# GpSimd head staging: Q, K and V gathered into one tile, with the V split reading from that tile

A Trainium2 kernel in raw Bass, reviewed for correctness before it was run.

## The reference

~~~python
import math
import jax, jax.numpy as jnp
from jax import lax
import numpy as np
D_MODEL = 2048
BATCH = 1
SEQ = 256
DEPTH = 1
DIFF_V_DIM = 128
DIFF_QK_DIM = 64
DIFF_WIDTH = D_MODEL // 2
DIFF_HEADS = DIFF_WIDTH // DIFF_V_DIM
FOX_HEAD_DIM = 128
FOX_WIDTH = D_MODEL // 2
FOX_HEADS = FOX_WIDTH // FOX_HEAD_DIM
ROPE_THETA = 500000.0
ROPE_DIM = DIFF_QK_DIM // 4
BLOCK_Q = 128
EPS = 1e-6
SPLIT_SIZES = (
    DIFF_HEADS * 2 * DIFF_QK_DIM,
    DIFF_HEADS * 2 * DIFF_QK_DIM,
    DIFF_WIDTH,
    DIFF_WIDTH,
    FOX_WIDTH,
    FOX_WIDTH,
    FOX_WIDTH,
    FOX_WIDTH,
    FOX_HEADS,
    D_MODEL,
    D_MODEL,
)
N_IN = sum(SPLIT_SIZES)
kernel_name = "hybrid_diffattn_fox_gated_block"
def rmsnorm(x, g):
    xf = x.astype(jnp.float32)
    y = xf * lax.rsqrt(jnp.mean(xf * xf, axis=-1, keepdims=True) + EPS)
    return (y * g.astype(jnp.float32)).astype(x.dtype)
def partial_rope(x, pos):
    half = ROPE_DIM // 2
    inv = ROPE_THETA ** (-jnp.arange(half, dtype=jnp.float32) * 2.0 / ROPE_DIM)
    ang = pos.astype(jnp.float32)[:, None] * inv[None, :]
    shape = (1, pos.shape[0]) + (1,) * (x.ndim - 3) + (half,)
    cos = jnp.cos(ang).reshape(shape).astype(x.dtype)
    sin = jnp.sin(ang).reshape(shape).astype(x.dtype)
    x1 = x[..., :half]
    x2 = x[..., half:ROPE_DIM]
    return jnp.concatenate([x1 * cos - x2 * sin, x2 * cos + x1 * sin, x[..., ROPE_DIM:]], axis=-1)
def causal_mask(q0, kend):
    qpos = jnp.arange(q0, q0 + BLOCK_Q)
    kpos = jnp.arange(kend)
    return qpos[:, None] >= kpos[None, :]
def diff_attention(q, k, v, lam):
    S = q.shape[1]
    scale = DIFF_QK_DIM ** -0.5
    outs = []
    for i in range(S // BLOCK_Q):
        q0, q1 = i * BLOCK_Q, (i + 1) * BLOCK_Q
        s = jnp.einsum('bqhmd,bkhmd->bhmqk', q[:, q0:q1], k[:, :q1]).astype(jnp.float32) * scale
        s = jnp.where(causal_mask(q0, q1), s, -jnp.inf)
        p = jax.nn.softmax(s, axis=-1)
        a = p[:, :, 0] - lam * p[:, :, 1]
        outs.append(jnp.einsum('bhqk,bkhd->bqhd', a.astype(v.dtype), v[:, :q1]))
    return jnp.concatenate(outs, axis=1)
def forgetting_attention(q, k, v, log_f):
    S = q.shape[1]
    scale = FOX_HEAD_DIM ** -0.5
    c = jnp.cumsum(log_f, axis=1).transpose(0, 2, 1)
    outs = []
    for i in range(S // BLOCK_Q):
        q0, q1 = i * BLOCK_Q, (i + 1) * BLOCK_Q
        s = jnp.einsum('bqhd,bkhd->bhqk', q[:, q0:q1], k[:, :q1]).astype(jnp.float32) * scale
        s = s + (c[:, :, q0:q1, None] - c[:, :, None, :q1])
        s = jnp.where(causal_mask(q0, q1), s, -jnp.inf)
        p = jax.nn.softmax(s, axis=-1)
        outs.append(jnp.einsum('bhqk,bkhd->bqhd', p.astype(v.dtype), v[:, :q1]))
    return jnp.concatenate(outs, axis=1)
def hybrid_mixer(h, w_in, lq1, lk1, lq2, lk2, g_subln, b_f, w_proj_a, w_proj_b, w_out, layer_idx):
    B, S, _ = h.shape
    pos = jnp.arange(S)
    z = jnp.einsum('bsd,dn->bsn', h, w_in)
    idx = np.cumsum(np.array(SPLIT_SIZES))[:-1].tolist()
    qa, ka, va, ga, qb, kb, vb, gb, fl, ma, mb = jnp.split(z, idx, axis=-1)
    qa = partial_rope(qa.reshape(B, S, DIFF_HEADS, 2, DIFF_QK_DIM), pos)
    ka = partial_rope(ka.reshape(B, S, DIFF_HEADS, 2, DIFF_QK_DIM), pos)
    va = va.reshape(B, S, DIFF_HEADS, DIFF_V_DIM)
    lam_init = 0.8 - 0.6 * math.exp(-0.3 * layer_idx)
    lam = (jnp.exp(jnp.sum(lq1.astype(jnp.float32) * lk1.astype(jnp.float32)))
           - jnp.exp(jnp.sum(lq2.astype(jnp.float32) * lk2.astype(jnp.float32))) + lam_init)
    oa = diff_attention(qa, ka, va, lam)
    oa = rmsnorm(oa, g_subln) * (1.0 - lam_init)
    oa = oa.reshape(B, S, DIFF_WIDTH) * jax.nn.silu(ga)
    ya = jnp.einsum('bsw,wd->bsd', oa, w_proj_a)
    log_f = jax.nn.log_sigmoid((fl + b_f).astype(jnp.float32))
    ob = forgetting_attention(qb.reshape(B, S, FOX_HEADS, FOX_HEAD_DIM),
                              kb.reshape(B, S, FOX_HEADS, FOX_HEAD_DIM),
                              vb.reshape(B, S, FOX_HEADS, FOX_HEAD_DIM), log_f)
    ob = ob.reshape(B, S, FOX_WIDTH) * jax.nn.silu(gb)
    yb = jnp.einsum('bsw,wd->bsd', ob, w_proj_b)
    m = jax.nn.sigmoid(ma) * ya + jax.nn.sigmoid(mb) * yb
    return jnp.einsum('bsd,de->bse', m, w_out)
def setup_inputs(seed: int = 0) -> dict:
    key = jax.random.key(seed)
    ks = jax.random.split(key, 14)
    f32 = jnp.float32
    x = jax.random.normal(ks[0], (BATCH, SEQ, D_MODEL), f32)
    g_norm = 1.0 + 0.02 * jax.random.normal(ks[1], (DEPTH, D_MODEL), f32)
    w_in = jax.random.normal(ks[2], (DEPTH, D_MODEL, N_IN), f32) * D_MODEL ** -0.5
    lambda_q1 = 0.1 * jax.random.normal(ks[3], (DEPTH, DIFF_QK_DIM), f32)
    lambda_k1 = 0.1 * jax.random.normal(ks[4], (DEPTH, DIFF_QK_DIM), f32)
    lambda_q2 = 0.1 * jax.random.normal(ks[5], (DEPTH, DIFF_QK_DIM), f32)
    lambda_k2 = 0.1 * jax.random.normal(ks[6], (DEPTH, DIFF_QK_DIM), f32)
    g_subln = 1.0 + 0.02 * jax.random.normal(ks[7], (DEPTH, DIFF_V_DIM), f32)
    b_forget = jax.random.uniform(ks[8], (DEPTH, FOX_HEADS), f32, minval=1.0, maxval=4.0)
    w_proj_a = jax.random.normal(ks[9], (DEPTH, DIFF_WIDTH, D_MODEL), f32) * DIFF_WIDTH ** -0.5
    w_proj_b = jax.random.normal(ks[10], (DEPTH, FOX_WIDTH, D_MODEL), f32) * FOX_WIDTH ** -0.5
    w_out = jax.random.normal(ks[11], (DEPTH, D_MODEL, D_MODEL), f32) * D_MODEL ** -0.5
    g_final = 1.0 + 0.02 * jax.random.normal(ks[12], (D_MODEL,), f32)
    return {"x": x, "g_norm": g_norm, "w_in": w_in,
            "lambda_q1": lambda_q1, "lambda_k1": lambda_k1,
            "lambda_q2": lambda_q2, "lambda_k2": lambda_k2,
            "g_subln": g_subln, "b_forget": b_forget,
            "w_proj_a": w_proj_a, "w_proj_b": w_proj_b, "w_out": w_out,
            "g_final": g_final}
def reference(x, g_norm, w_in, lambda_q1, lambda_k1, lambda_q2, lambda_k2, g_subln,
              b_forget, w_proj_a, w_proj_b, w_out, g_final):
    for l in range(DEPTH):
        h = rmsnorm(x, g_norm[l])
        x = x + hybrid_mixer(h, w_in[l], lambda_q1[l], lambda_k1[l], lambda_q2[l], lambda_k2[l],
                             g_subln[l], b_forget[l], w_proj_a[l], w_proj_b[l], w_out[l], l)
    return rmsnorm(x, g_final)
_drawn_inputs = setup_inputs
def setup_inputs(seed=0):
    import zlib
    import numpy as np
    out = dict(_drawn_inputs(seed))
    spreads = {}
    factors = {'g_norm': 4.816,
     'lambda_q1': 8.0,
     'lambda_k1': 5.904,
     'lambda_q2': 8.0,
     'lambda_k2': 2.718,
     'g_subln': 8.0,
     'g_final': 2.903}
    for name, (base, spread) in spreads.items():
        noise = np.random.default_rng([zlib.crc32(name.encode()), seed]).standard_normal(out[name].shape)
        drawn = base * np.exp(spread * noise) if base else spread * noise
        out[name] = __import__('jax').numpy.asarray(drawn.astype(out[name].dtype))
    for name, factor in factors.items():
        out[name] = (out[name] * factor).astype(out[name].dtype)
    return out
~~~

## The kernel before

This version passed the check below.

Parts that the change does not touch are left out, as marked.

~~~python
import math
import numpy as np
import concourse.bass as bass
from concourse import mybir
from contextlib import ExitStack
P = 128
D_MODEL = 2048
SEQ = 256
M_TILES = SEQ // P
KT = D_MODEL // P
HEADS = 8
HD = 128
QK = 64
WIDTH = 1024
ROPE_HALF = 8
EPS = 1e-6
NEG = -3.0e38
LAM_INIT = 0.8 - 0.6 * math.exp(-0.3 * 0)
CHUNK = 512
RING = 4
TILES = 8
SPLIT_AHEAD = 4
DIFF_COL = 0
FOX_COL = 4 * WIDTH
FL_COL = 8 * WIDTH
MERGE_COL = FL_COL + HEADS
Q_OFF, K_OFF, V_OFF, G_OFF = 0, WIDTH, 2 * WIDTH, 3 * WIDTH
C_ZERO, C_MASK, C_TRI, C_COS, C_SIN, C_SEL, C_ALL = 0, P, 2 * P, 3 * P, 3 * P + 16, 3 * P + 32, 3 * P + 40
def build(nc, x, g_norm, w_in, lq1, lk1, lq2, lk2, g_subln, b_forget, w_a, w_b, w_out, g_final,
# ... lines 30 to 32 left out
    ALU = mybir.AluOpType
    ACT = mybir.ActivationFunctionType
    AX = mybir.AxisListType
    ds = bass.ds
    w_in_v = w_in[0].rearrange("(k p) n -> p k n", p=P)
    w_a_v = w_a[0].rearrange("(k p) n -> p k n", p=P)
# ... lines 39 to 42 left out
    c_rows_dram = nc.dram_tensor("c_rows_dram", [HEADS, SEQ], fp32, kind="Internal").ap()
    ctx = ExitStack()
    with ctx:
        def sb(name, shape, dt=fp32):
            return ctx.enter_context(nc.sbuf_tensor(name, shape, dt))
        def bank(name):
            return ctx.enter_context(nc.psum_tensor(name, [P, 512], fp32))
        def sem(name):
            return ctx.enter_context(nc.semaphore(name))
# ... lines 52 to 54 left out
        hT_hi = sb("hT_hi", [P, KT, SEQ], fp32r)
        hT_lo = sb("hT_lo", [P, KT, SEQ], fp32r)
        fox_z = sb("fox_z", [P, M_TILES, 4 * WIDTH])
        diff_z = sb("diff_z", [P, M_TILES, 4 * WIDTH])
        oT_hi = sb("oT_hi", [P, 2 * HEADS, SEQ], fp32r)
        oT_lo = sb("oT_lo", [P, 2 * HEADS, SEQ], fp32r)
        rows = sb("rows", [P, HEADS * SEQ])
        ident = sb("ident", [P, P])
        consts = sb("consts", [P, C_ALL])
        g_col = sb("g_col", [P, KT])
        o_scale = sb("o_scale", [P, 2])
        b_row = sb("b_row", [P, HEADS])
        lam_dot = sb("lam_dot", [P, 2])
        lam_exp = sb("lam_exp", [P, 2])
        neg_lam = sb("neg_lam", [P, 1])
        ssq = sb("ssq", [P, M_TILES])
        ms = sb("ms", [P, M_TILES])
        neg_half = sb("neg_half", [P, M_TILES])
        rstd = sb("rstd", [P, M_TILES])
        fl = sb("fl", [P, M_TILES, HEADS])
        fl_abs = sb("fl_abs", [P, M_TILES, HEADS])
        log_f = sb("log_f", [P, M_TILES, HEADS])
        c_nat = sb("c_nat", [P, M_TILES, HEADS])
        c_neg = sb("c_neg", [HEADS, SEQ])
        qk_nat = sb("qk_nat", [P, M_TILES, 2, HD])
        qkT_hi = sb("qkT_hi", [P, 2, SEQ], fp32r)
        qkT_lo = sb("qkT_lo", [P, 2, SEQ], fp32r)
        v_hi = sb("v_hi", [P, M_TILES, HD], fp32r)
        v_lo = sb("v_lo", [P, M_TILES, HD], fp32r)
        bias = sb("bias", [P, 3 * P])
        probs = sb("probs", [P, 2, 3 * P])
        wait_slot = sb("wait_slot", [P, 1])
        pool_wait_slot = sb("pool_wait_slot", [P, 1])
        row_max = sb("row_max", [P, 4])
        neg_max = sb("neg_max", [P, 4])
        sums = sb("sums", [P, 4])
        inv = sb("inv", [P, 4])
        pT_hi = sb("pT_hi", [P, 3 * P], fp32r)
        pT_lo = sb("pT_lo", [P, 3 * P], fp32r)
        gate_tanh = sb("gate_tanh", [P, M_TILES, HD])
        gate = sb("gate", [P, M_TILES, HD])
        og = sb("og", [P, M_TILES, HD])
        o_ssq = sb("o_ssq", [P, M_TILES])
        o_ms = sb("o_ms", [P, M_TILES])
        o_rstd = sb("o_rstd", [P, M_TILES])
        y_ssq = sb("y_ssq", [P, M_TILES, 4])
        y_part = sb("y_part", [P, M_TILES])
        last_hi = oT_hi[:].rearrange("p (t a) n -> p t (a n)", t=4).rearrange("p t (k n) -> p t k n", k=2)
        last_lo = oT_lo[:].rearrange("p (t a) n -> p t (a n)", t=4).rearrange("p t (k n) -> p t k n", k=2)
        early = diff_z[:, 1, :]
        wfl = early[:, 0:P].rearrange("p (k h) -> p k h", k=KT)
        lam_in = early[:, P:P + 4 * QK].rearrange("p (i d) -> p i d", i=4)
        lam_tmp = early[:, 3 * P:4 * P].rearrange("p (i d) -> p i d", i=2)
        ones = early[:, 4 * P:5 * P]
        gn_rows = early[0:KT, 5 * P:6 * P]
        flT = early[0:2 * HEADS, 6 * P:6 * P + SEQ]
        wfl_parts = qkT_hi[:].rearrange("p i n -> p (i n)")[:, 0:KT * 2 * HEADS + P - 2 * HEADS]
# ... lines 112 to 117 left out
        sum_parts = consts[0:2 * HEADS, C_SEL:C_SEL + HEADS]
        x_sb = diff_z[:, 0, :].rearrange("p (m n) -> p m n", m=M_TILES)
        y_sb = diff_z[:, 1, :].rearrange("p (m n) -> p m n", m=M_TILES)
        m_a = diff_z[:, 1, 0:2 * CHUNK].rearrange("p (m n) -> p m n", m=M_TILES)
        m_b = diff_z[:, 1, 2 * CHUNK:4 * CHUNK].rearrange("p (m n) -> p m n", m=M_TILES)
        rope_t = fox_z[:, 0, 0:4 * 4 * HEADS * ROPE_HALF].rearrange("p (i b c) -> p i b c", i=4, c=ROPE_HALF)
        yg = fox_z[:, 0, :].rearrange("p (m n) -> p m n", m=M_TILES)
        square_out = fox_z[:, 1, :].rearrange("p (m n) -> p m n", m=M_TILES)
        Z = [bank(f"Z{i}") for i in range(4)]
        A, B, C, Dk = bank("A"), bank("B"), bank("C"), bank("Dk")
        T_BANKS = [A, B, C, Dk]
        SMALL = 16 * 7
        raw_loaded = [sem(f"raw_loaded{i}") for i in range(RING)]
        hi_ready, lo_ready, w_used = sem("hi_ready"), sem("lo_ready"), sem("w_used")
        evac = [sem("evac0"), sem("evac1")]
        x_loaded = [sem(f"x_loaded{i}") for i in range(TILES)]
        ident_ready, gn_loaded, small_loaded = sem("ident_ready"), sem("gn_loaded"), sem("small_loaded")
        wfl_loaded = sem("wfl_loaded")
        gT_done, g_col_ready = sem("gT_done"), sem("g_col_ready")
        xT_done, xh_ready, xl_ready = sem("xT_done"), sem("xh_ready"), sem("xl_ready")
        x_squared, ms_ready, rstd_ready = sem("x_squared"), sem("ms_ready"), sem("rstd_ready")
        pool_const = sem("pool_const")
        wfl_hi_ready, wfl_ready = sem("wfl_hi_ready"), sem("wfl_ready")
        flT_done, flT_ready = sem("flT_done"), sem("flT_ready")
        fl_done, fl_ready, softplus_ready, log_f_ready = sem("fl_done"), sem("fl_ready"), sem("softplus_ready"), sem("log_f_ready")
        c_done, c_nat_ready, cT_done, c_neg_ready = sem("c_done"), sem("c_nat_ready"), sem("cT_done"), sem("c_neg_ready")
        c_stored, rows_loaded = sem("c_stored"), sem("rows_loaded")
        lam_dots, lam_exps, lam_ready = sem("lam_dots"), sem("lam_exps"), sem("lam_ready")
        act_step, dve_step, pool_step = sem("act_step"), sem("dve_step"), sem("pool_step")
        scale_ready, tanh_ready = sem("scale_ready"), sem("tanh_ready")
        qk_ready, bias_ready = sem("qk_ready"), sem("bias_ready")
        v_hi_ready, v_ready = sem("v_hi_ready"), sem("v_ready")
        qkT_done, qkT_hi_ready, qkT_ready = sem("qkT_done"), sem("qkT_hi_ready"), sem("qkT_ready")
        scores_done, max_ready, exp_done, probs_ready = sem("scores_done"), sem("max_ready"), sem("exp_done"), sem("probs_ready")
        pT_done, pT_hi_ready, pT_ready, o_done = sem("pT_done"), sem("pT_hi_ready"), sem("pT_ready"), sem("o_done")
        o_ms_ready = sem("o_ms_ready")
        o_squared, o_rstd_ready, og_ready = sem("o_squared"), sem("o_rstd_ready"), sem("og_ready")
        oT_done, oT_hi_ready, oT_lo_ready = sem("oT_done"), sem("oT_hi_ready"), sem("oT_lo_ready")
        merge_tanh, m_ready, mT_done = sem("merge_tanh"), sem("m_ready"), sem("mT_done")
        mT_hi_ready, mT_lo_ready = sem("mT_hi_ready"), sem("mT_lo_ready")
        xres_loaded, gf_loaded = sem("xres_loaded"), sem("gf_loaded")
        y_squared, yg_ready = sem("y_squared"), sem("yg_ready")
        y_ms_ready, y_rstd_ready = sem("y_ms_ready"), sem("y_rstd_ready")
        out_ready, out_stored = [sem("out_ready0"), sem("out_ready1")], sem("out_stored")
        block = ctx.enter_context(nc.Block())
        @block.sync
        def _(sp):
            def load(c, j, src):
                if not (isinstance(c, int) and 8 * c + j < RING):
                    sp.wait_ge(lo_ready, 8 * c + (j - RING + 1))
                sp.dma_start(w_raw[:, j % RING], src).then_inc(raw_loaded[j % RING], 16)
            for j in range(TILES):
                sp.dma_start(x_sb[:, :, 2 * j * P:(2 * j + 2) * P], x_v[:, :, 2 * j * P:(2 * j + 2) * P]).then_inc(x_loaded[j], 16)
                load(0, j, w_in_v[:, 2 * j:2 * j + 2, FOX_COL:FOX_COL + CHUNK])
            with sp.Fori(1, 8) as c:
                for j in range(TILES):
                    load(c, j, w_in_v[:, 2 * j:2 * j + 2, ds(c * CHUNK + FOX_COL, CHUNK)])
            with sp.Fori(8, 16) as c:
                for j in range(TILES):
                    load(c, j, w_in_v[:, 2 * j:2 * j + 2, ds(c * CHUNK + (DIFF_COL - 8 * CHUNK), CHUNK)])
            with sp.Fori(16, 24) as c:
                for j in range(TILES):
                    load(c, j, w_in_v[:, 2 * j:2 * j + 2, ds(c * CHUNK + (MERGE_COL - 16 * CHUNK), CHUNK)])
            with sp.Fori(24, 28) as c:
                for j in range(TILES):
                    w = w_a_v if j < 4 else w_b_v
                    k = 2 * (j % 4)
                    load(c, j, w[:, k:k + 2, ds(c * CHUNK - 24 * CHUNK, CHUNK)])
            sp.wait_ge(oT_done, 2 * HEADS)
            sp.dma_start(x_sb, x_v).then_inc(xres_loaded, 16)
            sp.dma_start(rows[:], g_final.rearrange("(a n) -> a n", a=1).to_broadcast([P, D_MODEL])).then_inc(gf_loaded, 16)
            with sp.Fori(28, 32) as c:
                for j in range(TILES):
                    load(c, j, w_out_v[:, 2 * j:2 * j + 2, ds(c * CHUNK - 28 * CHUNK, CHUNK)])
            for m in range(M_TILES):
                sp.wait_ge(out_ready[1], m + 1)
# ... lines 194 to 196 left out
        def _(pe):
# ... lines 198 to 201 left out
            def tile(c, j, pair, stat_hi, stat_lo, k0, first, last):
                pe.wait_ge(hi_ready, 8 * c + (j + 1))
                pe.wait_ge(lo_ready, 8 * c + (j + 1))
                for kk in range(2):
                    for m in range(M_TILES):
                        tok = slice(m * P, (m + 1) * P)
                        mm = split_product(Z[2 * pair + m][:], stat_hi[:, k0 + kk, tok], stat_lo[:, k0 + kk, tok],
                                           w_hi[:, j % RING, kk], w_lo[:, j % RING, kk], first and kk == 0, last and kk == 1)
                mm.then_inc(w_used, 1)
            def banks_free(fill):
                pe.wait_ge(evac[0], fill - 1)
                pe.wait_ge(evac[1], fill - 1)
            def z_tile(c, j, pair):
                tile(c, j, pair, hT_hi, hT_lo, 2 * j, j == 0, j == TILES - 1)
            def x_transposes(j):
                pe.wait_ge(x_loaded[j], 16)
                if j == 3:
                    pe.wait_ge(g_col_ready, 1)
                if j >= 4:
                    pe.wait_ge(xl_ready, j - 3)
                for kk in range(2):
                    for m in range(M_TILES):
                        k = 2 * j + kk
                        mm = pe.transpose(T_BANKS[j % 4][:, (2 * kk + m) * P:(2 * kk + m + 1) * P],
                                          x_sb[:, m, k * P:(k + 1) * P], ident[:])
                mm.then_inc(xT_done, 1)
            def head_transposes(g):
                pe.wait_ge(qk_ready, g + 1)
                for i in range(2):
                    for m in range(M_TILES):
                        mm = pe.transpose(A[:, (2 * i + m) * P:(2 * i + m + 1) * P], qk_nat[:, m, i, :], ident[:])
                mm.then_inc(qkT_done, 1)
            def scores(g, maps):
                pe.wait_ge(qkT_ready, g + 1)
                for i in range(maps):
                    part = slice(0, P) if maps == 1 else slice(i * QK, (i + 1) * QK)
                    for q, keys, cols in ((slice(0, P), slice(0, P), slice(0, P)),
                                          (slice(P, 2 * P), slice(0, 2 * P), slice(P, 3 * P))):
                        mm = split_product((B, C)[i][:, cols], qkT_hi[part, 0, q], qkT_lo[part, 0, q],
                                           qkT_hi[part, 1, keys], qkT_lo[part, 1, keys], True, True)
                mm.then_inc(scores_done, 1)
            def prob_transposes(ready, count):
                pe.wait_ge(ready, count)
                for b in range(3):
                    mm = pe.transpose(Dk[:, b * P:(b + 1) * P], probs[:, 0, b * P:(b + 1) * P], ident[:])
                mm.then_inc(pT_done, 1)
            def values(g):
                pe.wait_ge(v_ready, g + 1)
                pe.wait_ge(pT_ready, g + 1)
                for b, (q, k) in enumerate(((0, 0), (1, 0), (1, 1))):
                    cols = slice(b * P, (b + 1) * P)
                    mm = split_product(A[:, q * P:(q + 1) * P], pT_hi[:, cols], pT_lo[:, cols],
                                       v_hi[:, k, :], v_lo[:, k, :], b < 2, b != 1)
                mm.then_inc(o_done, 1)
            def gated_transposes(g):
                pe.wait_ge(og_ready, g + 1)
                for m in range(M_TILES):
                    mm = pe.transpose(Dk[:, m * P:(m + 1) * P], og[:, m, :], ident[:])
                mm.then_inc(oT_done, 1)
            def merged_transposes(n):
                pe.wait_ge(m_ready, n + 1)
                for i in range(4):
                    for m in range(M_TILES):
                        mm = pe.transpose((A, B)[i // 2][:, (2 * (i % 2) + m) * P:(2 * (i % 2) + m + 1) * P],
                                          m_a[:, m, i * P:(i + 1) * P], ident[:])
                mm.then_inc(mT_done, 1)
            pe.wait_ge(ident_ready, 2)
            pe.wait_ge(gn_loaded, 16)
            pe.matmul(Dk[:, 0:KT], gn_rows, ident[0:KT, 0:KT], start=True, stop=True).then_inc(gT_done, 1)
            x_transposes(0)
            x_transposes(1)
# ... lines 273 to 279 left out
            for k in range(KT):
                for n, part in enumerate((hT_hi, hT_lo)):
                    mm = pe.matmul(A[:, 0:SEQ], wfl_parts[:, 2 * HEADS * k:2 * HEADS * k + P], part[:, k, :],
                                   start=(k == 0 and n == 0), stop=(k == KT - 1 and n == 1))
            mm.then_inc(flT_done, 1)
            for j in range(TILES):
                z_tile(1, j, 1)
                if j == 0:
                    pe.wait_ge(flT_ready, 1)
                    pe.wait_ge(small_loaded, SMALL)
                    for m in range(M_TILES):
                        mm = pe.matmul(B[:, m * HEADS:(m + 1) * HEADS], flT[:, m * P:(m + 1) * P], sum_parts, start=True, stop=True)
                    mm.then_inc(fl_done, 1)
                if j == 2:
                    pe.wait_ge(log_f_ready, 1)
# ... lines 295 to 298 left out
                if j == 4:
                    pe.wait_ge(c_nat_ready, 1)
                    for m in range(M_TILES):
                        mm = pe.matmul(C[0:HEADS, m * P:(m + 1) * P], c_nat[:, m, :], ident[:], start=True, stop=True)
                    mm.then_inc(cT_done, 1)
            with pe.Fori(1, 4) as i:
                for half in range(2):
# ... lines 306 to 363 left out
            for m in range(M_TILES):
                tok = slice(m * P, (m + 1) * P)
                for j in range(TILES):
# ... lines 367 to 370 left out
                    for kk in range(2):
                        k = 2 * j + kk
                        mm = split_product(Z[2 + m][:], hT_hi[:, k, tok], hT_lo[:, k, tok], hi[:, kk], lo[:, kk],
                                           k == 0, k == KT - 1)
                mm.then_inc(w_used, 1)
        @block.scalar
        def _(act):
# ... lines 378 to 381 left out
            def evacuate(c, half, z, col):
                act.wait_ge(w_used, 8 * c + 8)
                act.activation(z[:, 0, ds(col, CHUNK)], Z[2 * half][:], ACT.Copy, scale=rstd[:, 0:1]).then_inc(evac[0], 1)
            def x_part(j):
                act.wait_ge(xT_done, j + 1)
# ... lines 387 to 407 left out
            act.wait_ge(rstd_ready, 1)
            evacuate(0, 0, fox_z, 0)
            for j in range(TILES):
                if j == 0:
# ... lines 412 to 420 left out
                split(1, j)
            evacuate(1, 1, fox_z, CHUNK)
            with act.Fori(1, 4) as i:
                for half in range(2):
                    c = 2 * i + half
                    for j in range(TILES):
                        split(c, j)
                    evacuate(c, half, fox_z, c * CHUNK)
            def qkT_hi_part(g, q_scale):
                act.wait_ge(qkT_done, g + 1)
                if q_scale is None:
                    act.activation(qkT_hi[:].rearrange("p i n -> p (i n)"), A[:], ACT.Copy).then_inc(qkT_hi_ready, 1)
                else:
# ... lines 434 to 438 left out
            def tanh(z, h, n):
                act.wait_ge(evac[0], n)
                act.wait_ge(evac[1], n)
                act.activation(gate_tanh[:], z[:, :, ds(h * HD + G_OFF, HD)], ACT.Tanh, scale=0.5).then_inc(tanh_ready, 1)
            def exps(g, maps, scale):
                act.wait_ge(max_ready, g + 1)
# ... lines 445 to 451 left out
            def gated_hi(g, branch):
                act.wait_ge(oT_done, g + 1)
                act.activation(oT_hi[:, ds(g, 1), :], Dk[:, 0:SEQ].rearrange("p (a n) -> p a n", a=1), ACT.Copy,
                               scale=o_scale[:, branch:branch + 1]).then_inc(oT_hi_ready, 1)
            act.wait_ge(scale_ready, 2)
            with act.Fori(4, 8) as i:
                for half in range(2):
                    c = 2 * i + half
                    for j in range(TILES):
                        if j == 0:
                            qkT_hi_part(c - 8, HD ** -0.5)
                        if j == 4:
                            pT_hi_part(c - 8)
# ... lines 465 to 539 left out
        def _(dve):
# ... lines 541 to 579 left out
            dve.wait_ge(rstd_ready, 1)
            evacuate(0, 0, fox_z, 0)
            for j in range(TILES):
                if j == 0:
# ... lines 584 to 597 left out
                if j == 4:
                    dve.wait_ge(cT_done, 1)
                    dve.tensor_scalar(c_neg[:], C[0:HEADS, 0:SEQ], -1.0, None, ALU.mult).then_inc(c_neg_ready, 1)
                if j == 5:
                    for i in range(2):
                        dve.tensor_tensor_reduce(lam_tmp[:, i], lam_in[:, 2 * i, :], lam_in[:, 2 * i + 1, :], 1.0, 0.0,
                                                 ALU.mult, ALU.add, lam_dot[:, i:i + 1]).then_inc(lam_dots, 1)
                if j == 7:
                    dve.wait_ge(lam_exps, 1)
                    chained(dve.tensor_tensor(neg_lam[:], lam_exp[:, 1:2], lam_exp[:, 0:1], ALU.subtract))
                    dve.tensor_scalar(neg_lam[:], neg_lam[:], -LAM_INIT, None, ALU.add).then_inc(lam_ready, 1)
                    dve.tensor_scalar(o_scale[:, 1:2], o_scale[:, 1:2], 0.5 * (1.0 - LAM_INIT), None, ALU.mult).then_inc(scale_ready, 1)
                split(1, j)
            evacuate(1, 1, fox_z, CHUNK)
            with dve.Fori(1, 4) as i:
                for half in range(2):
                    c = 2 * i + half
                    for j in range(TILES):
                        split(c, j)
                    evacuate(c, half, fox_z, c * CHUNK)
            def masked_max(S, i, add0, add1):
                if i == 0:
# ... lines 620 to 624 left out
            def qkT_lo_part(g, q_scale):
                dve.wait_ge(qkT_hi_ready, g + 1)
                if q_scale is None:
                    dve.tensor_tensor(qkT_lo[:].rearrange("p i n -> p (i n)"), A[:],
                                      qkT_hi[:].rearrange("p i n -> p (i n)").bitcast(fp32), ALU.subtract).then_inc(qkT_ready, 1)
# ... lines 630 to 637 left out
            def gate_product(z, h, g):
                dve.wait_ge(tanh_ready, g + 1)
                dve.scalar_tensor_tensor(gate[:], gate_tanh[:], 1.0, z[:, :, ds(h * HD + G_OFF, HD)],
                                         ALU.add, ALU.mult).then_inc(dve_step, 1)
            def gated_lo(g, branch):
                dve.wait_ge(oT_hi_ready, g + 1)
                dve.scalar_tensor_tensor(oT_lo[:, ds(g, 1), :], Dk[:, 0:SEQ].rearrange("p (a n) -> p a n", a=1),
                                         o_scale[:, branch:branch + 1], oT_hi[:, ds(g, 1), :].bitcast(fp32),
                                         ALU.mult, ALU.subtract).then_inc(oT_lo_ready, 1)
            s0 = step[0]
            with dve.Fori(4, 8) as i:
                for half in range(2):
                    c = 2 * i + half
                    steps = 3 * c + (s0 - 24)
                    for j in range(TILES):
                        if j == 0:
                            qkT_lo_part(c - 8, HD ** -0.5)
                        if j == 1:
                            dve.wait_ge(scores_done, c - 7)
                            dve.wait_ge(bias_ready, 2 * c - 14)
                            masked_max(B, 0, bias[:, 0:P], bias[:, P:3 * P])
                            dve.wait_ge(dve_step, steps + 2)
                            dve.tensor_scalar(neg_max[:, 0:2], row_max[:, 0:2], -1.0, None, ALU.mult).then_inc(max_ready, 1)
                        if j == 3:
                            dve.wait_ge(exp_done, c - 7)
                            dve.reciprocal(inv[:, 0:2], sums[:, 0:2])
                            gate_product(fox_z, c - 8, c - 8)
                        if j == 4:
                            pT_lo_part(c - 8)
# ... lines 667 to 675 left out
                        split(c, j)
                    evacuate(c, half, diff_z, c * CHUNK - 8 * CHUNK)
            s1 = s0 + 3 * HEADS
            with dve.Fori(8, 12) as i:
                for half in range(2):
                    c = 2 * i + half
                    steps = 9 * c + (s1 - 144)
                    for j in range(TILES):
                        if j == 0:
                            qkT_lo_part(c - 8, None)
                        if j == 1:
                            dve.wait_ge(scores_done, c - 7)
                            for mp, S in enumerate((B, C)):
                                masked_max(S, mp, mask, zero_mask)
                            dve.wait_ge(dve_step, steps + 4)
                            dve.tensor_scalar(neg_max[:], row_max[:], -(QK ** -0.5), None, ALU.mult).then_inc(max_ready, 1)
                        if j == 2:
                            dve.wait_ge(exp_done, c - 7)
                            dve.reciprocal(inv[:], sums[:]).then_inc(dve_step, 1)
                            dve.wait_ge(dve_step, steps + 5)
                            dve.tensor_scalar(inv[:, 2:4], inv[:, 2:4], neg_lam[:, 0:1], None, ALU.mult).then_inc(dve_step, 1)
                            dve.wait_ge(dve_step, steps + 6)
                            for m, sl in enumerate((slice(0, P), slice(P, 3 * P))):
                                dve.tensor_scalar(probs[:, 1, sl], probs[:, 1, sl], inv[:, 2 + m:3 + m], None,
                                                  ALU.mult).then_inc(dve_step, 1)
                            dve.wait_ge(dve_step, steps + 8)
# ... lines 702 to 705 left out
                        if j == 3:
                            gate_product(diff_z, c - 16, c - 8)
                        if j == 4:
                            pT_lo_part(c - 8)
                        if j == 5:
                            dve.wait_ge(o_squared, c - 15)
                            dve.tensor_scalar(o_ms[:], o_ssq[:], 1.0 / HD, EPS, ALU.mult, ALU.add).then_inc(o_ms_ready, 1)
                        if j == 6:
                            dve.wait_ge(o_rstd_ready, c - 15)
# ... lines 715 to 721 left out
                        split(c, j)
                    evacuate(c, half, fox_z, c * CHUNK - 16 * CHUNK)
            def merged_lo(n):
                for b in range(2):
                    dve.wait_ge(mT_hi_ready, 2 * n + (b + 1))
                    dve.scalar_tensor_tensor(hT_lo[:, ds(4 * n + 2 * b, 2), :], (A, B)[b][:].rearrange("p (a n) -> p a n", a=2),
                                             0.5, hT_hi[:, ds(4 * n + 2 * b, 2), :].bitcast(fp32),
                                             ALU.mult, ALU.subtract).then_inc(mT_lo_ready, 1)
            def gate_branch(n, branch, dst):
                dve.wait_ge(w_used, 8 * n + (8 * 24 + 4 + 4 * branch))
                dve.wait_ge(merge_tanh, 2 * n + (1 + branch))
                for m in range(M_TILES):
                    dve.scalar_tensor_tensor(dst[:, m, :], fox_z[:, m, ds(n * CHUNK + branch * D_MODEL, CHUNK)], 1.0,
                                             Z[2 * branch + m][:], ALU.add, ALU.mult).then_inc(evac[m], 1)
            def projection(n):
# ... lines 737 to 772 left out
            for m in range(M_TILES):
# ... lines 774 to 780 left out
                dve.wait_ge(yg_ready, 6)
                dve.tensor_scalar(yg[:, m, 2 * CHUNK:3 * CHUNK], yg[:, m, 2 * CHUNK:3 * CHUNK], rstd[:, m:m + 1], None, ALU.mult)
                dve.scalar_tensor_tensor(yg[:, m, 3 * CHUNK:], y_sb[:, m, 3 * CHUNK:], rstd[:, m:m + 1], rows[:, 3 * CHUNK:],
                                         ALU.mult, ALU.mult).then_inc(out_ready[1], 1)
        @block.gpsimd
        def _(pool):
            step = [0]
            def chained(ins):
                step[0] += 1
                ins.then_inc(pool_step, 1)
                pool.wait_ge(pool_step, step[0])
            pool.memset(ident[:], 0.0).then_inc(ident_ready, 1)
            pool.wait_ge(ident_ready, 1)
            pool.affine_select(out=ident[:], in_=ident[:], compare_op=ALU.not_equal, fill=1.0, base=0,
                               pattern=[[-1, P]], channel_multiplier=1).then_inc(ident_ready, 1)
            pool.dma_start(consts[:], consts_in).then_inc(small_loaded, 16)
            pool.dma_start(o_scale[:, 1:2], g_subln.rearrange("a d -> d a")).then_inc(small_loaded, 16)
            pool.dma_start(b_row[:], b_forget.to_broadcast([P, HEADS])).then_inc(small_loaded, 16)
            pool.dma_start(wfl, w_in_v[:, :, FL_COL:FL_COL + HEADS]).then_inc(wfl_loaded, 16)
            for i, v in enumerate((lq1, lk1, lq2, lk2)):
                pool.dma_start(lam_in[:, i, :], v.to_broadcast([P, QK])).then_inc(small_loaded, 16)
            pool.memset(ones, 1.0).then_inc(pool_const, 1)
            pool.memset(neg_half[:], -0.5).then_inc(pool_const, 1)
            pool.wait_ge(pool_const, 2)
            pool.wait_ge(ms_ready, 1)
            pool.tensor_tensor(rstd[:], ms[:], neg_half[:], ALU.pow).then_inc(rstd_ready, 1)
            pool.wait_ge(c_neg_ready, 1)
            pool.dma_start(c_rows_dram, c_neg[:]).then_inc(c_stored, 16)
            pool.wait_ge(c_stored, 16)
            pool.dma_start(rows[:], c_rows_dram.rearrange("(a h) n -> a (h n)", a=1).to_broadcast([P, HEADS * SEQ])).then_inc(rows_loaded, 16)
            def past(c):
                pool.wait_ge(w_used, 8 * c - 2)
            def head_copy(z, h):
                src = z[:, :, 0:2 * WIDTH].rearrange("p m (i n) -> p m i n", i=2)[:, :, :, ds(h * HD, HD)]
                pool.tensor_copy(qk_nat[:], src).then_inc(qk_ready, 1)
            def head_v(z, h, g, c=None):
                if c is not None:
                    pool.wait_ge(w_used, 8 * c - 1)
                v = z[:, :, ds(h * HD + V_OFF, HD)]
                pool.tensor_copy(v_hi[:], v).then_inc(v_hi_ready, 1)
                pool.wait_ge(v_hi_ready, g + 1)
                pool.memset(pool_wait_slot[:], 0.0)
                pool.tensor_tensor(v_lo[:], v, v_hi[:].bitcast(fp32), ALU.subtract).then_inc(v_ready, 1)
            def head_bias(h, steps):
                for m, sl in enumerate((slice(0, P), slice(P, 3 * P))):
                    n = (m + 1) * P
                    pool.tensor_tensor(bias[:, sl], rows[:].rearrange("p (h n) -> p h n", h=HEADS)[:, ds(h, 1), 0:n],
                                       c_nat[:, m, ds(h, 1)].unsqueeze(2).to_broadcast([P, 1, n]),
                                       ALU.add).then_inc(pool_step, 1)
                pool.wait_ge(pool_step, steps)
                for sl in (slice(0, P), slice(2 * P, 3 * P)):
                    pool.tensor_tensor(bias[:, sl], bias[:, sl], mask, ALU.add).then_inc(bias_ready, 1)
            def evacuated(n):
                pool.wait_ge(evac[0], n)
                pool.wait_ge(evac[1], n)
            evacuated(6)
            pool.wait_ge(rows_loaded, 16)
            pool.wait_ge(c_nat_ready, 1)
            head_copy(fox_z, 0)
            head_bias(0, step[0] + 2)
            head_v(fox_z, 0, 0)
            with pool.Fori(9, 16) as c:
                past(c)
                head_copy(fox_z, c - 8)
                head_bias(c - 8, 2 * c + (step[0] + 2 - 16))
                head_v(fox_z, c - 8, c - 8, c)
            step[0] += 2 * HEADS
            evacuated(12)
            for m in range(M_TILES):
                blocks = diff_z[:, m, 0:2 * WIDTH].rearrange("p (b d) -> p b d", d=QK)
                x1, x2 = blocks[:, :, 0:ROPE_HALF], blocks[:, :, ROPE_HALF:2 * ROPE_HALF]
                shape = [P, 2 * 2 * HEADS, ROPE_HALF]
                cos_m, sin_m = (t[:, m, :].unsqueeze(1).to_broadcast(shape) for t in (cos, sin))
                for i, (u, v) in enumerate(((x1, cos_m), (x2, sin_m), (x2, cos_m), (x1, sin_m))):
                    ins = pool.tensor_tensor(rope_t[:, i], u, v, ALU.mult)
                chained(ins)
                pool.tensor_tensor(x1, rope_t[:, 0], rope_t[:, 1], ALU.subtract)
                chained(pool.tensor_tensor(x2, rope_t[:, 2], rope_t[:, 3], ALU.add))
            evacuated(14)
            past(16)
            head_copy(diff_z, 0)
            head_v(diff_z, 0, 8, 16)
            def head_rstd(c):
                pool.wait_ge(o_ms_ready, c - 15)
                pool.tensor_tensor(o_rstd[:], o_ms[:], neg_half[:], ALU.pow).then_inc(o_rstd_ready, 1)
            with pool.Fori(16, 23) as c:
                head_rstd(c)
                past(c + 1)
                head_copy(diff_z, c - 15)
                head_v(diff_z, c - 15, c - 7, c + 1)
            head_rstd(23)
            pool.wait_ge(gf_loaded, 16)
            for n in range(3):
                sl = slice(n * CHUNK, (n + 1) * CHUNK)
                for m in range(M_TILES):
                    pool.wait_ge(evac[m], 33 + n)
                    pool.tensor_tensor(yg[:, m, sl], y_sb[:, m, sl], rows[:, sl], ALU.mult).then_inc(yg_ready, 1)
            for m in range(M_TILES):
                pool.wait_ge(y_ms_ready, 3 + m)
                pool.tensor_tensor(rstd[:, m:m + 1], ms[:, m:m + 1], neg_half[:, m:m + 1], ALU.pow).then_inc(y_rstd_ready, 1)
def kernel(x, g_norm, w_in, lambda_q1, lambda_k1, lambda_q2, lambda_k2, g_subln, b_forget,
           w_proj_a, w_proj_b, w_out, g_final):
    import concourse.bacc as bacc
    from concourse.bass_utils import run_bass_kernel_spmd
    pos = np.arange(SEQ, dtype=np.float32)
    inv_freq = np.float32(500000.0) ** (-np.arange(ROPE_HALF, dtype=np.float32) * 2.0 / (2 * ROPE_HALF))
    angle = (pos[:, None] * inv_freq[None, :].astype(np.float32)).reshape(M_TILES, P, ROPE_HALF).transpose(1, 0, 2)
    i = np.arange(P)
    consts = np.zeros((P, C_ALL), np.float32)
    consts[:, C_MASK:C_MASK + P] = np.where(i[:, None] >= i[None, :], 0.0, NEG)
    consts[:, C_TRI:C_TRI + P] = i[:, None] <= i[None, :]
    consts[0:2 * HEADS, C_SEL:C_SEL + HEADS] = np.tile(np.eye(HEADS), (2, 1))
    consts[:, C_COS:C_COS + 16] = np.cos(angle).reshape(P, 16)
    consts[:, C_SIN:C_SIN + 16] = np.sin(angle).reshape(P, 16)
# ... lines 895 to 899 left out
    for name, value in named.items():
        a = np.ascontiguousarray(value)
        arrays[f"in_{name}"] = a
        args.append(nc.dram_tensor(f"in_{name}", a.shape, mybir.dt.from_np(a.dtype), kind="ExternalInput").ap())
    args.append(nc.dram_tensor("out_y", (1, SEQ, D_MODEL), mybir.dt.float32, kind="ExternalOutput").ap())
# ... lines 905 to 908 left out
~~~

## The change

For each head, the GpSimd engine already copied Q and K out of the projection buffer into a contiguous staging tile. The change widens that tile to hold V as well, so one `tensor_copy` with a register-held offset gathers all three. `head_v` then forms `v_hi` and `v_lo` from the fixed slice `qkv_nat[:, :, 2, :]`, so it no longer needs a dynamic address into `fox_z` or `diff_z`. The small memset that stood between the `v_hi_ready` wait and the subtraction is dropped along with its `pool_wait_slot` tensor.

~~~diff
--- before.py
+++ after.py
@@ -75,17 +75,16 @@
         fl_abs = sb("fl_abs", [P, M_TILES, HEADS])
         log_f = sb("log_f", [P, M_TILES, HEADS])
         c_nat = sb("c_nat", [P, M_TILES, HEADS])
         c_neg = sb("c_neg", [HEADS, SEQ])
-        qk_nat = sb("qk_nat", [P, M_TILES, 2, HD])
+        qkv_nat = sb("qkv_nat", [P, M_TILES, 3, HD])
         qkT_hi = sb("qkT_hi", [P, 2, SEQ], fp32r)
         qkT_lo = sb("qkT_lo", [P, 2, SEQ], fp32r)
         v_hi = sb("v_hi", [P, M_TILES, HD], fp32r)
         v_lo = sb("v_lo", [P, M_TILES, HD], fp32r)
         bias = sb("bias", [P, 3 * P])
         probs = sb("probs", [P, 2, 3 * P])
         wait_slot = sb("wait_slot", [P, 1])
-        pool_wait_slot = sb("pool_wait_slot", [P, 1])
         row_max = sb("row_max", [P, 4])
         neg_max = sb("neg_max", [P, 4])
         sums = sb("sums", [P, 4])
         inv = sb("inv", [P, 4])
@@ -144,9 +143,9 @@
         c_stored, rows_loaded = sem("c_stored"), sem("rows_loaded")
         lam_dots, lam_exps, lam_ready = sem("lam_dots"), sem("lam_exps"), sem("lam_ready")
         act_step, dve_step, pool_step = sem("act_step"), sem("dve_step"), sem("pool_step")
         scale_ready, tanh_ready = sem("scale_ready"), sem("tanh_ready")
-        qk_ready, bias_ready = sem("qk_ready"), sem("bias_ready")
+        qkv_ready, bias_ready = sem("qkv_ready"), sem("bias_ready")
         v_hi_ready, v_ready = sem("v_hi_ready"), sem("v_ready")
         qkT_done, qkT_hi_ready, qkT_ready = sem("qkT_done"), sem("qkT_hi_ready"), sem("qkT_ready")
         scores_done, max_ready, exp_done, probs_ready = sem("scores_done"), sem("max_ready"), sem("exp_done"), sem("probs_ready")
         pT_done, pT_hi_ready, pT_ready, o_done = sem("pT_done"), sem("pT_hi_ready"), sem("pT_ready"), sem("o_done")
@@ -225,12 +224,12 @@
                         mm = pe.transpose(T_BANKS[j % 4][:, (2 * kk + m) * P:(2 * kk + m + 1) * P],
                                           x_sb[:, m, k * P:(k + 1) * P], ident[:])
                 mm.then_inc(xT_done, 1)
             def head_transposes(g):
-                pe.wait_ge(qk_ready, g + 1)
+                pe.wait_ge(qkv_ready, g + 1)
                 for i in range(2):
                     for m in range(M_TILES):
-                        mm = pe.transpose(A[:, (2 * i + m) * P:(2 * i + m + 1) * P], qk_nat[:, m, i, :], ident[:])
+                        mm = pe.transpose(A[:, (2 * i + m) * P:(2 * i + m + 1) * P], qkv_nat[:, m, i, :], ident[:])
                 mm.then_inc(qkT_done, 1)
             def scores(g, maps):
                 pe.wait_ge(qkT_ready, g + 1)
                 for i in range(maps):
@@ -810,17 +809,17 @@
             pool.dma_start(rows[:], c_rows_dram.rearrange("(a h) n -> a (h n)", a=1).to_broadcast([P, HEADS * SEQ])).then_inc(rows_loaded, 16)
             def past(c):
                 pool.wait_ge(w_used, 8 * c - 2)
             def head_copy(z, h):
-                src = z[:, :, 0:2 * WIDTH].rearrange("p m (i n) -> p m i n", i=2)[:, :, :, ds(h * HD, HD)]
-                pool.tensor_copy(qk_nat[:], src).then_inc(qk_ready, 1)
-            def head_v(z, h, g, c=None):
+                src = z[:, :, 0:3 * WIDTH].rearrange("p m (i n) -> p m i n", i=3)[:, :, :, ds(h * HD, HD)]
+                pool.tensor_copy(qkv_nat[:], src).then_inc(qkv_ready, 1)
+            def head_v(g, c=None):
                 if c is not None:
                     pool.wait_ge(w_used, 8 * c - 1)
-                v = z[:, :, ds(h * HD + V_OFF, HD)]
+                v = qkv_nat[:, :, 2, :]
+                pool.wait_ge(qkv_ready, g + 1)
                 pool.tensor_copy(v_hi[:], v).then_inc(v_hi_ready, 1)
                 pool.wait_ge(v_hi_ready, g + 1)
-                pool.memset(pool_wait_slot[:], 0.0)
                 pool.tensor_tensor(v_lo[:], v, v_hi[:].bitcast(fp32), ALU.subtract).then_inc(v_ready, 1)
             def head_bias(h, steps):
                 for m, sl in enumerate((slice(0, P), slice(P, 3 * P))):
                     n = (m + 1) * P
@@ -837,14 +836,14 @@
             pool.wait_ge(rows_loaded, 16)
             pool.wait_ge(c_nat_ready, 1)
             head_copy(fox_z, 0)
             head_bias(0, step[0] + 2)
-            head_v(fox_z, 0, 0)
+            head_v(0)
             with pool.Fori(9, 16) as c:
                 past(c)
                 head_copy(fox_z, c - 8)
                 head_bias(c - 8, 2 * c + (step[0] + 2 - 16))
-                head_v(fox_z, c - 8, c - 8, c)
+                head_v(c - 8, c)
             step[0] += 2 * HEADS
             evacuated(12)
             for m in range(M_TILES):
                 blocks = diff_z[:, m, 0:2 * WIDTH].rearrange("p (b d) -> p b d", d=QK)
@@ -858,17 +857,17 @@
                 chained(pool.tensor_tensor(x2, rope_t[:, 2], rope_t[:, 3], ALU.add))
             evacuated(14)
             past(16)
             head_copy(diff_z, 0)
-            head_v(diff_z, 0, 8, 16)
+            head_v(8, 16)
             def head_rstd(c):
                 pool.wait_ge(o_ms_ready, c - 15)
                 pool.tensor_tensor(o_rstd[:], o_ms[:], neg_half[:], ALU.pow).then_inc(o_rstd_ready, 1)
             with pool.Fori(16, 23) as c:
                 head_rstd(c)
                 past(c + 1)
                 head_copy(diff_z, c - 15)
-                head_v(diff_z, c - 15, c - 7, c + 1)
+                head_v(c - 7, c + 1)
             head_rstd(23)
             pool.wait_ge(gf_loaded, 16)
             for n in range(3):
                 sl = slice(n * CHUNK, (n + 1) * CHUNK)
~~~

## The check

The check is the build for the chip, then a run in the instruction-level simulator with its race detector on. The run must end, and the outputs must be finite and agree with the reference within bounds. The ways it can end:

A. it passes
B. a data race: two accesses to the same memory (SBUF, PSUM or DRAM) that nothing orders, a PSUM bank conflict among them
C. a semaphore race: a wait that different increments can meet, or an increment or clear that is not ordered with a wait and can change what the wait sees
D. deadlock or hang: instructions wait on each other for ever, whether the build finds the cycle, the simulator stops, or the run times out
E. NaN or inf turns up in an output or on the way
F. wrong values: finite, but they differ from the reference by more than the check allows
G. a read of memory that was never written or still holds another tile's data, or an access out of bounds
H. the build refuses the kernel: no space, an operand or instruction that the hardware rules do not allow, or a check of the builder such as low-precision accumulation
I. the chip stops the program with an error

## The review, before the run

**V present at the earlier read.** V occupies columns 2048 to 3071, which are chunks 4 and 5 of each branch. `evacuated(6)` precedes the first fox copy and covers chunks 0 to 5. `evacuated(14)` precedes the first diff copy and covers chunks 12 and 13. RoPE touches only `0:2 * WIDTH`. Safe.

**Layout.** `z[:, :, 0:3 * WIDTH]` splits into i=3, n=1024. The source and `qkv_nat[:]` are both [128, 2, 3, 128], with three free dimensions as before. The largest offset is 7*128, within n. Slot 2 is V, and PE still reads slots 0 and 1.

**RAW inside Pool.** `pool.wait_ge(qkv_ready, g + 1)` stands before the `v_hi` copy. Counts:
- Fox head g is copy g+1.
- `head_v(8, 16)` waits for 9, after eight fox copies and one diff copy.
- `head_v(c - 7, c + 1)` at c=16 waits for 10, and ten copies have been issued.
- At c=22 it waits for 16.

Only Pool increments `qkv_ready`, and every wait follows its own copy, so there is no cycle.

**v_hi to v_lo.** The wait on `v_hi_ready` remains, so the memset supplied no ordering. `head_bias` already places a register-valued wait in front of a static `tensor_tensor`, and `v_lo` now has that form.

**v_hi and v_lo reuse against PE.** `pool.wait_ge(w_used, 8 * c - 1)` is unchanged.

**qkv_nat against PE.** `past(c)` waits for tile 5 of chunk c-1. The previous head's transposes feed that chunk's early score work, so they come earlier in PE order.

**qkv_nat against Pool itself (least trust).** `v_lo` of head g-1 reads slot 2, and `head_copy` of head g rewrites it.
- In the diff loop, `head_rstd(c)` waits on `o_ms_ready`. That descends from `o_done`, and so from PE's wait on `v_ready`. Ordered.
- At the fox-to-diff switch, the rope `chained` waits are on later Pool instructions. Ordered.
- In the fox loop (c=9..15) only `past(c)`, `w_used >= 8c-2`, stands between them. The separate `8c-1` wait in `head_v` suggests that `values(g-1)` may sit after tile 5, so `8c-2` would not carry `v_ready`. What remains is Pool program order.

That last pair is a read followed by a write on one in-order engine. It covers the same partitions, so each Q7 core finishes its own reads before starting the next instruction. The Trainium skill's GPSIMD reference warns about a later read of partitions that a different core wrote, which is not this case. It is physically safe. A detector that demands a semaphore even for a same-engine write after read would flag it. The `v_hi` copy's read is covered by the `v_hi_ready` wait.

**Buffer reuse of z.** Only `head_copy` now reads V from `z`, and earlier than before. Later overwrites of `fox_z` (chunks 16 onward) and `diff_z` (such as the `x` reload after `oT_done`) remain downstream of `qkv_ready` through PE. `rope_t` is written after Pool self-waits that follow the last fox copy.

**SBUF space.** Taking the three hidden weight rings as 16 KiB each, the old tensors total about 211,140 bytes per partition. The new tile adds 1024 and the dropped slot returns 4, giving about 212,160. With 32-byte padding the total is about 212,544. The Trainium skill's SBUF page gives about 208 KiB usable, which is 212,992. It fits with a few hundred bytes to spare; 64-byte padding would overflow.

**Numerics.** The staging copy is fp32 to fp32, so `v_hi` and `v_lo` receive the same values as before. No uninitialised byte is read, because the copy fills all three slots.

Chances: A 64, B 22, C 1, D 2, E 0, F 1, G 1, H 8, I 1.

Forecast: A.

## The result

The version failed with a data race.

~~~text
RaceCondition: Single-core race (core 0)
WRITE(qkv_nat) without proper synchronization with prior op READ(qkv_nat) which is Pool instruction #27, but this WRITE is only synchronized with Pool instructions through #26.
Prior Instruction I-4234 :  PL TensorTensor wait:S[v_hi_ready]>=1 out=[dt.float32r@v_lo_set:[[256, 128], [1, 256]]] in=[dt.float32@qkv_nat_set+256:[[768, 128], [384, 2], [1, 128]], dt.float32@v_hi_set:[[256, 128], [1, 256]]] op=AluOpType.subtract  update:S[v_ready]++1
Current Instruction I-4245 :  PL TensorCopy out=[dt.float32@qkv_nat_set:[[768, 128], [1, 768]]] in=[dt.float32@fox_z_set:R[Pool_tmp_4252][[8192, 128], [4096, 2], [1024, 3], [1, 128]]]  update:S[qkv_ready]++1
~~~

## The repair

A later version passed the same check. Against the failing version:

~~~diff
--- before.py
+++ after.py
@@ -803,76 +803,77 @@
             pool.wait_ge(pool_const, 2)
             pool.wait_ge(ms_ready, 1)
             pool.tensor_tensor(rstd[:], ms[:], neg_half[:], ALU.pow).then_inc(rstd_ready, 1)
             pool.wait_ge(c_neg_ready, 1)
             pool.dma_start(c_rows_dram, c_neg[:]).then_inc(c_stored, 16)
             pool.wait_ge(c_stored, 16)
             pool.dma_start(rows[:], c_rows_dram.rearrange("(a h) n -> a (h n)", a=1).to_broadcast([P, HEADS * SEQ])).then_inc(rows_loaded, 16)
             def past(c):
                 pool.wait_ge(w_used, 8 * c - 2)
-            def head_copy(z, h):
+            def head_copy(z, h, g=None):
+                if g is not None:
+                    pool.wait_ge(v_ready, g)
                 src = z[:, :, 0:3 * WIDTH].rearrange("p m (i n) -> p m i n", i=3)[:, :, :, ds(h * HD, HD)]
                 pool.tensor_copy(qkv_nat[:], src).then_inc(qkv_ready, 1)
-            def head_v(g, c=None):
+            def head_v(z, h, g, c=None):
                 if c is not None:
                     pool.wait_ge(w_used, 8 * c - 1)
-                v = qkv_nat[:, :, 2, :]
+                pool.tensor_copy(v_hi[:], z[:, :, ds(h * HD + V_OFF, HD)]).then_inc(v_hi_ready, 1)
                 pool.wait_ge(qkv_ready, g + 1)
-                pool.tensor_copy(v_hi[:], v).then_inc(v_hi_ready, 1)
                 pool.wait_ge(v_hi_ready, g + 1)
-                pool.tensor_tensor(v_lo[:], v, v_hi[:].bitcast(fp32), ALU.subtract).then_inc(v_ready, 1)
+                pool.tensor_tensor(v_lo[:], qkv_nat[:, :, 2, :], v_hi[:].bitcast(fp32), ALU.subtract).then_inc(v_ready, 1)
             def head_bias(h, steps):
                 for m, sl in enumerate((slice(0, P), slice(P, 3 * P))):
                     n = (m + 1) * P
                     pool.tensor_tensor(bias[:, sl], rows[:].rearrange("p (h n) -> p h n", h=HEADS)[:, ds(h, 1), 0:n],
                                        c_nat[:, m, ds(h, 1)].unsqueeze(2).to_broadcast([P, 1, n]),
                                        ALU.add).then_inc(pool_step, 1)
                 pool.wait_ge(pool_step, steps)
                 for sl in (slice(0, P), slice(2 * P, 3 * P)):
                     pool.tensor_tensor(bias[:, sl], bias[:, sl], mask, ALU.add).then_inc(bias_ready, 1)
             def evacuated(n):
                 pool.wait_ge(evac[0], n)
                 pool.wait_ge(evac[1], n)
             evacuated(6)
             pool.wait_ge(rows_loaded, 16)
             pool.wait_ge(c_nat_ready, 1)
             head_copy(fox_z, 0)
             head_bias(0, step[0] + 2)
-            head_v(0)
+            head_v(fox_z, 0, 0)
             with pool.Fori(9, 16) as c:
                 past(c)
-                head_copy(fox_z, c - 8)
+                head_copy(fox_z, c - 8, c - 8)
                 head_bias(c - 8, 2 * c + (step[0] + 2 - 16))
-                head_v(c - 8, c)
+                head_v(fox_z, c - 8, c - 8, c)
             step[0] += 2 * HEADS
             evacuated(12)
             for m in range(M_TILES):
                 blocks = diff_z[:, m, 0:2 * WIDTH].rearrange("p (b d) -> p b d", d=QK)
                 x1, x2 = blocks[:, :, 0:ROPE_HALF], blocks[:, :, ROPE_HALF:2 * ROPE_HALF]
                 shape = [P, 2 * 2 * HEADS, ROPE_HALF]
                 cos_m, sin_m = (t[:, m, :].unsqueeze(1).to_broadcast(shape) for t in (cos, sin))
                 for i, (u, v) in enumerate(((x1, cos_m), (x2, sin_m), (x2, cos_m), (x1, sin_m))):
                     ins = pool.tensor_tensor(rope_t[:, i], u, v, ALU.mult)
                 chained(ins)
                 pool.tensor_tensor(x1, rope_t[:, 0], rope_t[:, 1], ALU.subtract)
                 chained(pool.tensor_tensor(x2, rope_t[:, 2], rope_t[:, 3], ALU.add))
             evacuated(14)
             past(16)
-            head_copy(diff_z, 0)
-            head_v(8, 16)
+            head_copy(diff_z, 0, 8)
+            head_v(diff_z, 0, 8, 16)
             def head_rstd(c):
                 pool.wait_ge(o_ms_ready, c - 15)
                 pool.tensor_tensor(o_rstd[:], o_ms[:], neg_half[:], ALU.pow).then_inc(o_rstd_ready, 1)
             with pool.Fori(16, 23) as c:
                 head_rstd(c)
                 past(c + 1)
-                head_copy(diff_z, c - 15)
-                head_v(c - 7, c + 1)
+                head_copy(diff_z, c - 15, c - 7)
+                head_v(diff_z, c - 15, c - 7, c + 1)
             head_rstd(23)
             pool.wait_ge(gf_loaded, 16)
             for n in range(3):
                 sl = slice(n * CHUNK, (n + 1) * CHUNK)
                 for m in range(M_TILES):
                     pool.wait_ge(evac[m], 33 + n)
                     pool.tensor_tensor(yg[:, m, sl], y_sb[:, m, sl], rows[:, sl], ALU.mult).then_inc(yg_ready, 1)
             for m in range(M_TILES):
                 pool.wait_ge(y_ms_ready, 3 + m)
~~~

## Why

**The lines at fault.** The change makes `head_v` read `qkv_nat` on Pool itself: `v = qkv_nat[:, :, 2, :]`, used by the `v_hi` copy and again by `pool.tensor_tensor(v_lo[:], v, v_hi[:].bitcast(fp32), ALU.subtract).then_inc(v_ready, 1)`. The next head's `pool.tensor_copy(qkv_nat[:], src)` overwrites that slot. At the reported copy, no semaphore wait tells Pool that the subtraction has completed before the copy starts.

Before the change this pair did not exist. The staging tile was read only by PE, and `v` came from `fox_z` or `diff_z`.

**The two instructions in the message.** The prior read has `wait:S[v_hi_ready]>=1`, a fixed value, and reads `qkv_nat_set+256`, which is slot 2. That is the subtraction in `head_v(0)`, before the loop. The write takes `fox_z` through a register, so it is the `head_copy` inside `pool.Fori(9, 16)`. The first such write after head 0 is trip c=9.

**The order of events.**
1. Pool waits for `v_hi_ready >= 1`, which covers its instructions through the `v_hi` copy.
2. The subtraction for head 0 issues and will increment `v_ready`.
3. Trip c=9 begins with `past(9)`, which is `w_used >= 70`: chunk 8 up to and including tile j=5.
4. The copy for head 1 writes `qkv_nat`.

`w_used >= 70` would order the pair if PE had already passed `pe.wait_ge(v_ready, g + 1)` in `values(0)`. The message says the write is "only synchronized with Pool instructions through #26", while the read is #27. So that wait does not carry the subtraction. The `8 * c - 1` wait in `head_v`, which guards `v_hi` and `v_lo`, comes after `head_copy` and is too late for the staging tile. Taking #26 to be the `v_hi` copy fits, but the numbering cannot be counted out exactly.

Trips c=10 to 15 have the same pattern by the code. The check stopped at the first report, so the run shows nothing about them. In the diff loop, `head_rstd(c)` waits on `o_ms_ready`. If the left-out code derives that from `o_done`, it descends from the `v_ready` wait of the previous head.

**The repair.** The decisive lines are `if g is not None:` and `pool.wait_ge(v_ready, g)` in `head_copy`, with `g` passed at every call but the first. Each subtraction adds one to `v_ready`, so head g waits for exactly g earlier subtractions: 1 at c=9, 8 at the first diff copy, 9 at the first diff-loop trip. All those increments come earlier in Pool's own program, so no cycle arises. This creates the missing order, rather than hiding the pair from the detector.

The return of `head_v(z, h, g)` and of a `v_hi` copy that reads `z` directly does not answer the message. The reported read is the subtraction, and it still reads `qkv_nat[:, :, 2, :]` in the passing version. The wait on `qkv_ready` only moves; it still orders the staging copy before the subtraction's read.

**Not settled.** The `v_ready` wait alone, with `head_v` left as it was, should suffice (not run). Whether the wait is needed outside the fox loop was not tested.

## On a chip

Probably only the checker objects. By the Trainium skill's GPSIMD Engine Reference, each Q7 core serves its own 16 partitions and starts the next Pool instruction once its share of the last is done, so the core that overwrites a partition of `qkv_nat` has already finished reading it. That is an inference from the page, whose measurement on the order of consecutive Pool instructions is of the cross-core read of freshly written partitions; no chip run of this pattern is shown.

## The review in hindsight

The review named the exact pair and loop, and even the failing condition: "A detector that demands a semaphore even for a same-engine write after read would flag it." It then gave B 22 and chose A. The cause was found and the wrong letter picked.

"What remains is Pool program order" was right, and nothing in the run contradicts "It is physically safe." The step that went wrong is the forecast drawn from them. The question was what the race detector accepts, and chip behaviour was put in its place. That program order would satisfy the detector was taken as the likelier case without a line to support it.

The printed code pointed the other way. `pool.wait_ge(w_used, 8 * c - 1)` stands before the rewrite of `v_hi`, which Pool also reads in the previous head's subtraction, the same kind of pair; in the fox loop the `pool_step` wait in `head_bias`, on Pool instructions later than that subtraction, stands before it too. In the rope loop, `chained` waits for the last add before the next `m` overwrites `rope_t`. Both same-engine write-after-read pairs sit behind a semaphore in the version that passed. In the fox loop the new pair had only the weaker `8 * c - 2` wait, and the review had already worked out that this need not carry `v_ready`.

The remaining checks, on counts of `qkv_ready`, layout, V being present in time and SBUF space, were not contradicted by the run.

## What to carry to other kernels

When an engine starts to read a tile that it also rewrites on the next trip, look for a semaphore wait that covers the last read before the rewrite. Here the race detector reported a same-engine write after read on Pool that rested on program order alone. When a read moves to another buffer, check that a wait before that buffer's next write covers the moved read: here `8 * c - 2` stood there, and it did not carry the subtraction's `v_ready` increment.
